# A change to a kernel

A Trainium2 kernel in Tile for eight cores. Each change is traced through the code before it is run; then its result is given, and at the end why.

## The inputs

From the reference program:

~~~python
D_MODEL = 2048
BATCH = 1
SEQ = 512
DEPTH = 2
CONV_CH = 1024
CONV_GROUPS = 8
CONV_K = 31
MLA_HEADS = 8
QK_NOPE = 128
QK_ROPE = 64
V_HEAD = 128
Q_RANK = 512
KV_RANK = 512
ROPE_BASE = 10000.0
Q_BLOCK = 128
MLA_WIDTH = MLA_HEADS * V_HEAD
HGRN_HEADS = 16
HGRN_EXPAND = 128
HGRN_FDIM = HGRN_HEADS * HGRN_EXPAND
HGRN_HEAD_V = D_MODEL // HGRN_HEADS
HGRN_CHUNK = 64
EPS = 1e-6
N_EVEN = (DEPTH + 1) // 2
N_ODD = DEPTH // 2
EVEN_MIX = CONV_CH + MLA_WIDTH
EVEN_IN = 3 * CONV_CH + Q_RANK + KV_RANK + QK_ROPE + MLA_WIDTH
ODD_IN = 2 * HGRN_FDIM + 2 * D_MODEL
kernel_name = "hybrid_conv_mla_hgrn2_gated"
_drawn_inputs = setup_float32
def setup_float32(seed: int = 0) -> dict:
    key = jax.random.key(0)
    ks = jax.random.split(key, 18)
    def nrm(k, shape, scale):
        return jax.random.normal(k, shape, jnp.float32) * scale
    def gain(k, shape):
        return 1.0 + 0.02 * jax.random.normal(k, shape, jnp.float32)
    return {
        "x": nrm(ks[0], (BATCH, SEQ, D_MODEL), 1.0),
        "ev_norm_g": gain(ks[1], (N_EVEN, D_MODEL)),
        "ev_w_in": nrm(ks[2], (N_EVEN, D_MODEL, EVEN_IN), D_MODEL ** -0.5),
        "conv_w": nrm(ks[3], (N_EVEN, CONV_K, CONV_CH), CONV_K ** -0.5),
        "conv_b": nrm(ks[4], (N_EVEN, CONV_CH), 0.02),
        "conv_ln_g": gain(ks[5], (N_EVEN, CONV_CH)),
        "conv_ln_b": nrm(ks[6], (N_EVEN, CONV_CH), 0.02),
        "mla_q_norm_g": gain(ks[7], (N_EVEN, Q_RANK)),
        "mla_w_uq": nrm(ks[8], (N_EVEN, Q_RANK, MLA_HEADS, QK_NOPE + QK_ROPE), Q_RANK ** -0.5),
        "mla_kv_norm_g": gain(ks[9], (N_EVEN, KV_RANK)),
        "mla_w_ukv": nrm(ks[10], (N_EVEN, KV_RANK, MLA_HEADS, QK_NOPE + V_HEAD), KV_RANK ** -0.5),
        "ev_w_out": nrm(ks[11], (N_EVEN, EVEN_MIX, D_MODEL), EVEN_MIX ** -0.5),
        "od_norm_g": gain(ks[12], (N_ODD, D_MODEL)),
        "od_w_in": nrm(ks[13], (N_ODD, D_MODEL, ODD_IN), D_MODEL ** -0.5),
        "hgrn_lb_logits": nrm(ks[14], (DEPTH, HGRN_FDIM), 0.5),
        "hgrn_norm_g": gain(ks[15], (N_ODD, HGRN_HEAD_V)),
        "od_w_out": nrm(ks[16], (N_ODD, D_MODEL, D_MODEL), D_MODEL ** -0.5),
        "final_norm_g": gain(ks[17], (D_MODEL,)),
    }
def setup_float32(seed=0):
    import zlib
    import numpy as np
    out = dict(_drawn_inputs(seed))
    spreads = {}
    factors = {'ev_norm_g': 4.98,
     'conv_b': 12.136,
     'conv_ln_g': 27.148,
     'conv_ln_b': 27.199,
     'mla_q_norm_g': 8.0,
     'mla_kv_norm_g': 8.0,
     'od_norm_g': 8.511,
     'hgrn_norm_g': 37.979,
     'final_norm_g': 7.983}
    for name, (base, spread) in spreads.items():
        noise = np.random.default_rng([zlib.crc32(name.encode()), seed]).standard_normal(out[name].shape)
        drawn = base * np.exp(spread * noise) if base else spread * noise
        out[name] = __import__('jax').numpy.asarray(drawn.astype(out[name].dtype))
    for name, factor in factors.items():
        out[name] = (out[name] * factor).astype(out[name].dtype)
    return out
def setup_inputs():
    return {k: jnp.asarray(v).astype(jnp.bfloat16) for k, v in setup_float32(0).items()}
~~~

## The kernel

This version passes the check below. Parts that the changes do not touch are left out, as marked.

~~~python
from contextlib import ExitStack
import numpy as np
from concourse import mybir
import concourse.bass as bass
F32 = mybir.dt.float32
BF = mybir.dt.bfloat16
U16 = mybir.dt.uint16
F16 = mybir.dt.float16
ALU = mybir.AluOpType
ACT = mybir.ActivationFunctionType
AX = mybir.AxisListType
R8 = ("core_a", "core_b", "hbm")
# ... lines 13 to 28 left out
def _consts():
    p = np.arange(128)
    ident = np.eye(128, dtype=np.float32)
    ones = np.ones((128, 128), np.float32)
    center = ident - 1.0 / 128
    neg = np.where(p[None, :] > p[:, None], -1e30, 0.0).astype(np.float32)
    dup = (p[:, None] % 64 == p[None, :] % 64).astype(np.float32)
    bfc = np.concatenate([ident, neg, dup], axis=1)
    inv = 1.0 / (10000.0 ** (np.arange(0, 64, 2, dtype=np.float32) / np.float32(64)))
    ang = np.arange(512, dtype=np.float32)[None, :] * inv.astype(np.float32)[:, None]
    cs = np.concatenate([np.cos(ang), np.cos(ang), -np.sin(ang), np.sin(ang)], axis=0)
# ... lines 40 to 44 left out
    f32c = np.concatenate([cs, pair] + own, axis=1).astype(np.float32)
    f16c = np.concatenate([ident, ones, center, perm], axis=1)
# ... lines 47 to 50 left out
    mk = np.concatenate([m.astype(np.float32) for m in masks], axis=1)
    return bfc, f32c, f16c, mk
def kernel(tc, ins, outs):
    nc = tc.nc
    V, S, G, T = nc.vector, nc.scalar, nc.gpsimd, nc.tensor
# ... lines 56 to 66 left out
    with tc.sbuf_pool(name="pp", bufs=1) as P, tc.psum_pool(name="ps", bufs=1) as PS, ExitStack() as es:
        es1 = ExitStack()
        P1 = es1.enter_context(tc.sbuf_pool(name="p1", bufs=1))
        K = es1.enter_context(tc.sbuf_pool(name="k1", bufs=2))
        def pmm(name="mm"):
            return PS.tile([128, 512], F32, name=name, tag="mm", bufs=6)
        def ptp(name="tp", dt=BF):
            return PS.tile([128, 512 if dt == F32 else 1024], dt, name=name, tag="tp", bufs=2)
        mhalf = P.tile([128, 1], F32, name="mhalf")
        G.memset(mhalf[:], -0.5)
        def rpow(ap):
            G.tensor_tensor(ap, ap, mhalf[:].to_broadcast(list(ap.shape)), op=ALU.pow)
# ... lines 79 to 87 left out
        f16c = P.tile([128, 512], F16, name="f16c")
        ident, neg, dup = (bfc[:, i * 128:(i + 1) * 128] for i in range(3))
        cs = f32c[:]
        identh, onesh, centerh, permh = (f16c[:, i * 128:(i + 1) * 128] for i in range(4))
        rows = P1.tile([128, 128], BF, name="rows")
        rowg = P1.tile([16, 128], BF, name="rowg")
        xh = P1.tile([128, 1024], BF, name="xh")
        wA = [P1.tile([128, 16, 128], BF, name=f"wA{i}") for i in range(5)]
# ... lines 96 to 102 left out
        csx = P1.tile([128, 72], F32, name="csx")
        def loadA_part(i, off, p0, p1):
            for h in range(2):
                nc.sync.dma_start(out=wA[i][:, h * 8 + 2 * p0:h * 8 + 2 * p1, :],
                                  in_=W_in[bass.ds(h * 1024 + p0 * 256, (p1 - p0) * 256), bass.ds(pid * 128 + off, 128)].rearrange("(k p) c -> p k c", p=128))
# ... lines 108 to 117 left out
        junk = P1.tile([128, 1024], BF, name="junk")
        S.activation(junk[:, 0:768], xh[:, 0:768], ACT.Square, accum_out=ss0[:, 0:1])
        V.tensor_tensor(junk[:, 768:1024], xh[:, 768:1024], xh[:, 768:1024], op=ALU.mult)
        V.tensor_reduce(ss0[:, 1:2], junk[:, 768:1024], axis=AX.X, op=ALU.add)
# ... lines 122 to 131 left out
        rowb = P1.tile([7, 128], BF, name="rowb")
# ... lines 133 to 137 left out
        pst = pmm("pst")
        T.matmul(pst[:, 0:2], lhsT=dupf[:], rhs=ss0[:, 0:2], start=True, stop=True)
        V.tensor_scalar(ss0[:, 2:3], pst[:, 1:2], pst[:, 0:1], 2048 * EPS, op0=ALU.add, op1=ALU.add)
        rpow(ss0[:, 2:3])
        dg0 = P1.tile([128, 128], F16, name="dg0")
        V.tensor_scalar(dg0[:], permh, ss0[:, 2:3], 2048 ** 0.5, op0=ALU.mult, op1=ALU.mult)
        vpg = ptp("vpg")
        T.transpose(vpg[:, 0:16], rowg[:], ident[0:16, 0:16])
        g_ev = P.tile([128, 16], F32, name="g_ev")
        V.tensor_copy(g_ev[:], vpg[:, 0:16])
        mineH = [P1.tile([128, 256], F16, name=f"mineH{p}") for p in range(4)]
        evH = [P1.tile([128, 8, 256], F16, name=f"evH{p}") for p in range(4)]
        hps = [pmm(f"hps{b}") for b in range(4)]
        for j in range(8):
            T.matmul(hps[j // 2][:, (j % 2) * 128:(j % 2 + 1) * 128], lhsT=xh[:, j * 128:(j + 1) * 128], rhs=dg0[:], start=True, stop=True)
        for p in range(4):
            V.tensor_tensor(
                mineH[p][:].rearrange("p (j h t) -> p j h t", j=2, h=2),
                hps[p][:, 0:256].rearrange("p (j h t) -> p j h t", j=2, h=2),
                g_ev[:].rearrange("p (h j) -> p j h", h=2)[:, 2 * p:2 * p + 2, :].unsqueeze(3).to_broadcast([128, 2, 2, 64]), op=ALU.mult)
        warm = ptp("warm", F32)
        for _ in range(5):
# ... lines 160 to 171 left out
        wkp = P1.tile([128, 16, 64], BF, name="wkp")
        nc.sync.dma_start(out=wkp[:], in_=W_in[:, 4096:4160].rearrange("(k p) c -> p k c", p=128))
        loadA(4, 2048)
        wuq = P1.tile([128, 4, 192], BF, name="wuq")
        nc.sync.dma_start(out=wuq[:], in_=ins["mla_w_uq"][0, :, 0, :].rearrange("(k p) c -> p k c", p=128))
        wukv = P1.tile([128, 4, 256], BF, name="wukv")
# ... lines 178 to 182 left out
        wB = [P.tile([128, 16, 256], BF, name=f"wB{i}") for i in range(4)]
# ... lines 184 to 195 left out
            V.tensor_copy(f32_cols(t, c, n), src)
        def get_ss(dst, t, c, n, lo=0, hi=8):
            V.tensor_reduce(dst, f32_cols(t, c, n)[:, lo:hi, :].rearrange("p r b -> p b r"), axis=AX.X, op=ALU.add)
        for t_ in kbs[0] + qbs[0] + kbs[1] + qbs[1] + Adiag:
            V.tensor_copy(t_[0:1, 0:1], mineH[3][0:1, 0:1])
            G.memset(t_[:], 0.0)
        def gemmA(i, part=range(16), ps=None):
            ps = ps or pmm(f"psA{i}")
            for n_ in part:
                p, jj, h = KORD[n_]
                T.matmul(ps[:].rearrange("p (r t) -> p r t", r=8), lhsT=wA[i][:, kidx(p, jj, h), :],
                         rhs=evH[p][:, :, (jj * 2 + h) * 64:(jj * 2 + h + 1) * 64], start=(n_ == 0), stop=(n_ == 15))
            return ps
        LW = 512 + 64 + 8
        mineL = P1.tile([128, LW], F16, name="mineL")
        ps = gemmA(0, range(4))
# ... lines 212 to 233 stand in the diff
        der = P.tile([128, 48], F32, name="der")
# ... lines 235 to 248 stand in the diff
        V.tensor_copy(wkr[:, :, 64:96], wkp[:, :, 32:64])
        V.tensor_copy(wkr[:, :, 96:128], wkp[:, :, 0:32])
        ps_g = gemmA(2)
        ops = {}
        def op(name):
            def reg(f):
                ops[name] = f
                return f
            return reg
        D = {}
        kp0 = P1.tile([128, 64], BF, name="kp0")
        evL = P1.tile([128, 8, LW], F16, name="evL")
        @op("Mpk")
        def _():
            D["pk"] = pk = pmm("pk")
            for n_, (p, jj, h) in enumerate(KORD):
                T.matmul(pk[:, 0:64], lhsT=wkr[:, kidx(p, jj, h), :], rhs=mineH[p][:, (jj * 2 + h) * 64:(jj * 2 + h + 1) * 64], start=(n_ == 0), stop=(n_ == 15))
        @op("Mvpb")
        def _():
            D["vpb"] = ptp("vpb")
            T.transpose(D["vpb"][:, 0:7], rowb[:], ident[0:7, 0:7])
        @op("Mkp0")
        def _():
            V.tensor_tensor(kp0[:], D["pk"][:, 0:64], csx[:, 0:64], op=ALU.mult)
        @op("Mdupm")
        def _():
            T.matmul(pss[:, 64:128], lhsT=dup, rhs=kp0[:], start=True, stop=True)
        @op("MmLc")
        def _():
            S.copy(mineL[:, 512:576], pss[:, 64:128])
            bcast(evL[:], mineL[:], "evL")
        @op("MpcA")
        def _():
            paced(wA[3][0:1, 0, 0:1], mineL[0:1, 575:576], wA[3][:], W_in[:, bass.ds(pid * 128 + 4160, 128)].rearrange("(k p) c -> p k c", p=128))
            nc.sync.dma_start(out=xr[:], in_=x[:, bass.ds(pid * 256, 256)].rearrange("(b p) c -> p b c", p=128))
            nc.sync.dma_start(out=wo1[:], in_=ins["ev_w_out"][0].rearrange("(k p) c -> p k c", p=128))
            nc.sync.dma_start(out=mk[:], in_=mk_d[:].rearrange("p (m c) -> p m c", m=6))
            nc.sync.dma_start(out=wB[1][:], in_=srcB(2048))
            nc.sync.dma_start(out=wB[0][:], in_=srcB(0))
        @op("Mtg")
        def _():
            D["tg"] = K.tile([128, 512], F32, name="tg", tag="tg", bufs=1)
            S.activation(D["tg"][:], ps_g[:], ACT.Tanh, scale=0.5)
# ... lines 292 to 343 stand in the diff
        @op("Mlb1")
        def _():
            V.tensor_tensor(der[:, 36:38], vec[:, 44:46], vec[:, 46:48], op=ALU.subtract)
        @op("Mlb2")
        def _():
            S.activation(der[:, 38:40], der[:, 36:38], ACT.Tanh, scale=0.5)
        @op("Mlb3")
        def _():
            V.tensor_scalar(lbm1, der[:, 38:40], 1.0, -0.5, op0=ALU.add, op1=ALU.mult)
            V.tensor_scalar(oml, der[:, 38:40], 1.0, 0.5, op0=ALU.add, op1=ALU.mult)
        saz = P1.tile([128, 512], F32, name="saz")
        @op("Maz0")
        def _():
            D["z"] = gemmA(4, range(2))
        @op("Maz1")
        def _():
            gemmA(4, range(2, 16), D["z"])
        @op("Mtzz")
        def _():
            D["tz"] = K.tile([128, 512], F32, name="tz", bufs=1)
            S.activation(D["tz"][:], D["z"][:], ACT.Tanh, scale=0.5)
        @op("Msaz")
        def _():
            V.scalar_tensor_tensor(saz[:], D["tz"][:], 1.0, D["z"][:], op0=ALU.add, op1=ALU.mult)
        @op("Mpc0")
        def _():
            D["c"] = [pmm("ps_c0")]
            for b in range(2):
                T.matmul(D["c"][0][:, b * 128:(b + 1) * 128], lhsT=yb[:, b * 128:(b + 1) * 128], rhs=centerh, start=True, stop=True)
        @op("Mpc1")
        def _():
            D["c"].append(pmm("ps_c1"))
            for b in range(2):
                T.matmul(D["c"][1][:, b * 128:(b + 1) * 128], lhsT=yb[:, (b + 2) * 128:(b + 3) * 128], rhs=centerh, start=True, stop=True)
        ln_sb = K.tile([128, 512], F16, name="ln_sb", bufs=1)
        ln_ss = K.tile([128, 8], F32, name="ln_ss", bufs=1)
        @op("Msq")
        def _():
# ... lines 382 to 384 left out
            G.tensor_scalar(ln_ss[:, 4:8], ln_ss[:, 0:4], 1.0 / 128, EPS, op0=ALU.mult, op1=ALU.add)
            rpow(ln_ss[:, 4:8])
        @op("Mlsb")
        def _():
            for a in (1, 0):
                V.tensor_copy(ln_sb[:, a * 256:(a + 1) * 256], D["c"][a][:, 0:256])
        @op("Mdgl")
        def _():
            D["ldg"] = []
            for c in range(4):
                dg = K.tile([128, 128], F16, name="dgl", bufs=4)
                V.tensor_scalar(dg[:], identh, ln_ss[:, 4 + c:5 + c], None, op0=ALU.mult)
                D["ldg"].append(dg)
        @op("Mlnn")
        def _():
            D["yn"] = o = pmm("ln_n")
            for c in range(4):
                T.matmul(o[:, c * 128:(c + 1) * 128], lhsT=ln_sb[:, c * 128:(c + 1) * 128], rhs=D["ldg"][c][:], start=True, stop=True)
        y2 = K.tile([128, 512], F32, name="y2", bufs=1)
        ty = K.tile([128, 512], F32, name="ty", bufs=1)
        mineA = P1.tile([128, 512], BF, name="mineA")
        evA = P.tile([128, 8, 512], BF, name="evA")
        @op("My2")
        def _():
            S.activation(y2[:], D["yn"][:], ACT.Identity, scale=der[:, 40:41], bias=der[:, 41:42])
        @op("Mty")
        def _():
            S.activation(ty[:], D["yn"][:], ACT.Tanh, scale=lng2, bias=lnb2)
        @op("Ms1")
        def _():
            D["s1"] = K.tile([128, 512], F32, name="s1", tag="tg", bufs=1)
            V.tensor_tensor(D["s1"][:], y2[:], saz[:], op=ALU.mult)
        @op("MmA")
        def _():
            V.scalar_tensor_tensor(mineA[:], ty[:], 1.0, D["s1"][:], op0=ALU.add, op1=ALU.mult)
            bcast(evA[:], mineA[:], "evA")
        wrot = P1.tile([128, 4, 128], BF, name="wrot")
# ... lines 422 to 425 left out
        kpT = P1.tile([128, 512], F16, name="kpT")
        qT = P1.tile([128, 512], F16, name="qT")
        qpT = P1.tile([128, 512], F16, name="qpT")
        kT = P1.tile([128, 512], F16, name="kT")
        vM = P1.tile([128, 4, 128], F16, name="vM")
        @op("Mwrot")
        def _():
            V.tensor_copy(wrot[:, :, 0:64], wuq[:, :, 128:192])
            V.tensor_copy(wrot[:, :, 64:96], wuq[:, :, 160:192])
            V.tensor_copy(wrot[:, :, 96:128], wuq[:, :, 128:160])
        @op("Mssl")
        def _():
            get_ss(ssl[:, 1, :], evL, 576, 4, 4, 8)
            get_ss(ssl[:, 0, :], evL, 576, 4, 0, 4)
            G.tensor_scalar(rk[:], ssl[:, 1, :], 1.0 / 512, EPS, op0=ALU.mult, op1=ALU.add)
            rpow(rk[:])
            G.tensor_scalar(rq[:], ssl[:, 0, :], 192.0 / 512, 192 * EPS, op0=ALU.mult, op1=ALU.add)
            rpow(rq[:])
        @op("MkpT")
        def _():
            V.tensor_copy(kpT[:].rearrange("p (r t) -> p r t", r=8), evL[:, :, 512:576])
        @op("Mdgk")
        def _():
            D["dgk"] = []
            for b in range(4):
                dg = K.tile([128, 128], F16, name="dgk", bufs=4)
                V.tensor_scalar(dg[:], identh, rk[:, b:b + 1], None, op0=ALU.mult)
                D["dgk"].append(dg)
        @op("Mrkps")
        def _():
            D["rkps"] = pmm("rk_ps")
            for b in range(4):
                T.matmul(D["rkps"][:, b * 128:(b + 1) * 128], lhsT=onesh, rhs=D["dgk"][b][:], start=True, stop=True)
        @op("Mrkbc")
        def _():
            S.copy(rkb[:], D["rkps"][:])
        def projT(w, slot0):
            ps = pmm("pproj")
            for k in range(4):
                T.matmul(ps[:], lhsT=w(k), rhs=evL[:, slot0 + k, 0:512], start=(k == 0), stop=(k == 3))
            return ps
        @op("MkTp")
        def _():
            D["kTp"] = projT(lambda k: wukv[:, k, 0:128], 4)
        @op("MkT")
        def _():
            V.tensor_tensor(kT[:], D["kTp"][:], rkb[:], op=ALU.mult)
        @op("Mpq")
        def _():
            D["pq"] = projT(lambda k: wuq[:, k, 0:128], 0)
        @op("MqT")
        def _():
            S.copy(qT[:], D["pq"][:])
        @op("Mpqp")
        def _():
            D["pqp"] = projT(lambda k: wrot[:, k, :], 0)
        @op("MqpT")
        def _():
            V.tensor_tensor(qpT[:], D["pqp"][:], cs, op=ALU.mult)
        @op("Mpsv")
        def _():
            D["psv"] = psv = pmm("psv")
# ... lines 488 to 490 left out
        @op("MvM")
        def _():
            for i in range(4):
                S.activation(vM[:, i, :], D["psv"][:, i * 128:(i + 1) * 128], ACT.Copy, scale=rk[:, i:i + 1])
        sbz = P1.tile([128, 512], F32, name="sbz")
# ... lines 496 to 498 left out
        pes = [K.tile([128, 512], F16, name=f"pe{i}", bufs=1) for i in range(4)]
        pTs = {}
        def attn(i):
# ... lines 502 to 505 left out
            def _():
                D["sc", i] = ps = pmm("ps_s")
                T.matmul(ps[:, 0:n], lhsT=qT[:, tok], rhs=kT[:, 0:n], start=True, stop=False)
                T.matmul(ps[:, 0:n], lhsT=qpT[:, tok], rhs=kpT[:, 0:n], start=False, stop=False)
                T.matmul(ps[:, i * 128:n], lhsT=ident, rhs=neg, start=False, stop=True)
            @op(f"Mmx{i}")
            def _():
                V.reduce_max(mx[:, 0:1], D["sc", i][:, 0:n], axis=AX.X)
                V.tensor_scalar(mx[:, 1:2], mx[:, 0:1], rq[:, i:i + 1], -1.0, op0=ALU.mult, op1=ALU.mult)
            @op(f"Me{i}")
            def _():
                S.activation(pe[:, 0:n], D["sc", i][:, 0:n], ACT.Exp, scale=rq[:, i:i + 1], bias=mx[:, 1:2], accum_out=mx[:, 2:3])
            @op(f"Msn{i}")
            def _():
                V.reciprocal(mx[:, 3:4], mx[:, 2:3])
                V.tensor_scalar(pe[:, 0:n], pe[:, 0:n], mx[:, 3:4], None, op0=ALU.mult)
            @op(f"Mpt{i}")
            def _():
                D["pt", i] = tp = ptp("tpP", F16)
                for j in range(i + 1):
                    T.transpose(tp[:, j * 128:(j + 1) * 128], pe[:, j * 128:(j + 1) * 128], identh)
            @op(f"MpT{i}")
            def _():
                pTs[i] = K.tile([128, n], F16, name=f"pT{i}", bufs=1)
                (S.copy if i % 2 == 0 else V.tensor_copy)(pTs[i][:], D["pt", i][:, 0:n])
            @op(f"Mpv{i}")
            def _():
                h = i // 2
                if ("o", h) not in D:
                    D["o", h] = pmm("ps_o")
# ... lines 536 to 539 left out
        def bz(a):
# ... lines 541 to 547 left out
            def _():
                D["bz", a] = pmm(f"ps_bz{a}")
                mm(range(8))
            @op(f"Mbz{a}b")
            def _():
                mm(range(8, 16))
            @op(f"Mtz{a}")
            def _():
                D["tb", a] = K.tile([128, 256], F32, name=f"tb{a}", bufs=1)
                S.activation(D["tb", a][:], D["bz", a][:, 0:256], ACT.Tanh, scale=0.5)
            @op(f"Msbz{a}")
            def _():
                V.scalar_tensor_tensor(sbz[:, cols], D["tb", a][:], 1.0, D["bz", a][:, 0:256], op0=ALU.add, op1=ALU.mult)
            @op(f"MmB{a}")
            def _():
                V.scalar_tensor_tensor(mineB[a][:], D["o", a][:, 0:256], 0.5, sbz[:, cols], op0=ALU.mult, op1=ALU.mult)
                bcast(evB[a][:], mineB[a][:], f"evB{a}")
# ... lines 565 to 567 left out
        @op("MdumA")
        def _():
            S.activation(dum[:, 0:1], ty[:, 0:1], ACT.Sigmoid, scale=0.0)
# ... lines 571 to 573 left out
        def xhalf(h):
            def mm(m, ks):
                for k in ks:
                    rhs = evA[:, k, h * 256:(h + 1) * 256] if k < 8 else evB[h][:, k - 8, :]
                    T.matmul(px[h, m][:, 0:256], lhsT=wo1[:, k, m * 128:(m + 1) * 128], rhs=rhs, start=False, stop=(k == 15), skip_group_check=True)
            def group(m):
                @op(f"Mxr{h}{m}")
                def _():
                    px[h, m] = pmm(f"ps_x{m}")
                    for b in range(2):
                        T.matmul(px[h, m][:, b * 128:(b + 1) * 128], lhsT=xr[:, h * 2 + b, m * 128:(m + 1) * 128], rhs=ident, start=(b == 0), stop=False, skip_group_check=True)
                @op(f"Mlo{h}{m}")
                def _():
                    mm(m, range(8))
                @op(f"Mhi{h}{m}")
                def _():
                    mm(m, range(8, 16))
                @op(f"Mxm{h}{m}")
                def _():
                    V.tensor_scalar(m1[h][m][:, 0:256], px[h, m][:, 0:256], g_od[:, m:m + 1], None, op0=ALU.mult)
                @op(f"Mxq{h}{m}")
                def _():
                    S.activation(sq1[h][:, m * 256:(m + 1) * 256], px[h, m][:, 0:256], ACT.Square)
            group(0)
            group(1)
            @op(f"Mss{h}")
            def _():
                D["ss", h] = ps = pmm("pss1")
                for b in range(2):
                    for m in range(2):
                        T.matmul(ps[:, b:b + 1], lhsT=sq1[h][:, m * 256 + b * 128:m * 256 + (b + 1) * 128], rhs=onesh[:, 0:1], start=(m == 0), stop=(m == 1))
            @op(f"Mpss{h}")
            def _():
                put_ss(m1[h][1], 256, D["ss", h][:, 0:2], 2)
            for m in range(2):
                ops[f"Mex{h}{m}"] = lambda m=m: bcast(ev1[h][m][:], m1[h][m][:], f"ev1_{h}{m}")
            @op(f"Mkeep{h}")
            def _():
                for m in range(2):
                    S.copy(x1b[h][:, m * 256:(m + 1) * 256], px[h, m][:, 0:256])
# ... lines 614 to 635 stand in the diff
            ops.pop(n_)()
        man.close()
        es1.close()
        PP = P
        P = es.enter_context(tc.sbuf_pool(name="p2", bufs=1, reuse_waits="tile"))
        K = es.enter_context(tc.sbuf_pool(name="k2", bufs=2, reuse_waits="tile"))
        man.enter_context(tc.manual_schedule(engines={ET.PE, ET.Activation, ET.DVE, ET.SP}))
        x1b = [P.tile([128, 512], BF, name=f"x1b{h}") for h in range(2)]
        ev1 = [[P.tile([128, 8, 256 + 4 * m], BF, name=f"ev1_{h}{m}") for m in range(2)] for h in range(2)]
        def v4(ap, d):
            return ap.rearrange("p (n d) -> p n d", d=d)
        def hv(ap):
            return ap.rearrange("p (a t) -> p a t", a=2)
        wo2 = P.tile([128, 16, 256], BF, name="wo2")
        gfin = P.tile([128, 256], BF, name="gfin")
        vtok = P.tile([128, 4, 256], BF, name="vtok")
# ... lines 652 to 656 left out
        @op("Wlate")
        def _():
            paced(wB[2][0:1, 0, 0:1], m1[1][1][0:1, 259:260], wB[2][:], srcB(4096))
            nc.sync.dma_start(out=wB[3][:], in_=srcB(6144))
            nc.sync.dma_start(out=wo2[:], in_=ins["od_w_out"][0].rearrange("(k p) c -> p k c", p=128))
            nc.sync.dma_start(out=gfin[:], in_=ins["final_norm_g"][:].partition_broadcast(128))
        def rb2(h):
            return st[h]["rb"][:].unsqueeze(1).to_broadcast([128, 2, 256])
        def dbl(buf, w, right, mul):
            b = v4(buf, 2 * w)
            sl = slice(w, 2 * w) if right else slice(0, w)
            V.tensor_tensor(b[:, :, sl], b[:, :, sl], mul.unsqueeze(2).to_broadcast([128, 512 // (2 * w), w]), op=ALU.mult)
        epst = P.tile([128, 1], F32, name="epst")
        G.memset(epst[:], EPS)
# ... lines 671 to 673 left out
        def half(h):
# ... lines 675 to 677 left out
            def _():
# ... lines 679 to 681 left out
                G.tensor_scalar(r[:], ssx[:], 1.0 / 2048, EPS, op0=ALU.mult, op1=ALU.add)
                rpow(r[:])
                d["ep"] = P.tile([128, 2], F32, name=f"ep{h}")
                G.tensor_scalar(d["ep"][:], ssx[:], EPS / 2048, EPS * EPS, op0=ALU.mult, op1=ALU.add)
            @op(f"dg{h}")
            def _():
                d["dgs"] = []
                for b in range(2):
                    dg = K.tile([128, 128], F16, name="dg", bufs=4)
# ... lines 691 to 693 left out
            def _():
                d["rps"] = pmm("r_ps")
                for b in range(2):
                    T.matmul(d["rps"][:, b * 128:(b + 1) * 128], lhsT=onesh, rhs=d["dgs"][b][:], start=True, stop=True)
            @op(f"rb{h}")
            def _():
                d["rb"] = P.tile([128, 256], F32, name=f"r1_bc{h}")
                S.copy(d["rb"][:], d["rps"][:, 0:256])
            def gemmB(c, sec):
                @op(f"{c}{h}a")
                def _():
                    d[c] = pmm(f"psB{sec}")
                    mm(0)
                @op(f"{c}{h}b")
                def _():
                    mm(1)
                def mm(m):
                    for hd in range(2):
                        for r in range(8):
                            T.matmul(d[c][:, hd * 256:(hd + 1) * 256], lhsT=wB[sec][:, r * 2 + m, hd * 128:(hd + 1) * 128],
                                     rhs=ev1[h][m][:, r, 0:256], start=(m == 0 and hd == 0 and r == 0), stop=(m == 1 and r == 7), skip_group_check=True)
# ... lines 715 to 717 left out
            def _():
                d["xf"] = K.tile([128, 512], F32, name="xf", bufs=1)
                V.tensor_tensor(hv(d["xf"][:]), hv(d["f"][:]), rb2(h), op=ALU.mult)
            @op(f"kg{h}")
            def _():
                d["KG"] = K.tile([128, 512], F32, name="KG", bufs=2)
                S.activation(d["KG"][:], d["xf"][:], ACT.Sigmoid, scale=-1.0)
            @op(f"f1{h}")
            def _():
                f1 = K.tile([128, 512], F32, name="f1", bufs=2)
                for hd in range(2):
                    S.activation(f1[:, hd * 256:(hd + 1) * 256], d["KG"][:, hd * 256:(hd + 1) * 256], ACT.Identity, scale=lbm1[:, hd:hd + 1], bias=1.0)
                d["tot"] = {1: f1}
            @op(f"kl{h}")
            def _():
                d["kl"] = K.tile([128, 512], BF, name="kl0", bufs=2)
                S.copy(d["kl"][:], d["KG"][:])
# ... lines 735 to 741 left out
            def _():
                d["ql1"] = K.tile([128, 512], BF, name="ql1", bufs=2)
                S.copy(d["ql1"][:], d["QF"][:])
            @op(f"ql0{h}")
            def _():
                d["ql0"] = K.tile([128, 512], BF, name="ql0", bufs=2)
                for hd in range(2):
                    cols = slice(hd * 256, (hd + 1) * 256)
                    S.activation(d["ql0"][:, cols], d["q"][:, cols], ACT.Copy, scale=oml[:, hd:hd + 1])
            def tots(w):
                return d["tot"][w][:].rearrange("p (n d) -> p n d", d=2)
            def levels(w):
                @op(f"t{h}_{w}")
                def _():
                    tv = tots(w // 2)
                    d["tot"][w] = K.tile([128, 512 // w], F32, name=f"tot{w}", bufs=2)
                    V.tensor_tensor(d["tot"][w][:], tv[:, :, 0], tv[:, :, 1], op=ALU.mult)
                @op(f"K{h}_{w}")
                def _():
                    dbl(d["KG"][:], w // 2, False, tots(w // 2)[:, :, 1])
                @op(f"kb{h}_{w}")
                def _():
                    if w == 256:
                        S.copy(K256[:], d["KG"][:])
                    else:
                        S.copy(v4(kbs[h][lv(w)][:], 2 * w)[:, :, 0:w], v4(d["KG"][:], 2 * w)[:, :, 0:w])
                @op(f"Q{h}_{w}")
                def _():
                    dbl(d["QF"][:], w // 2, True, tots(w // 2)[:, :, 0])
                @op(f"qb{h}_{w}")
                def _():
                    if w == 256:
                        S.copy(Q256[:], d["QF"][:])
                    else:
                        S.copy(v4(qbs[h][lv(w)][:], 2 * w)[:, :, w:2 * w], v4(d["QF"][:], 2 * w)[:, :, w:2 * w])
            for w in (2, 4, 8, 16, 32, 64, 128, 256):
                levels(w)
            def tiles(w):
                @op(f"L{h}_{w}")
                def _():
                    kl = d["kl"] if w < 2 else kbs[h][lv(w)]
                    ql = d[f"ql{w}"] if w < 2 else qbs[h][lv(w)]
                    d["L", w] = ps = pmm("ps_A")
                    for c in range(4):
                        if w == 64:
                            T.matmul(ps[0:64, c * 64:(c + 1) * 64], lhsT=kl[:, c * 128:c * 128 + 64], rhs=ql[:, c * 128 + 64:(c + 1) * 128], start=True, stop=True)
                        else:
                            T.matmul(ps[:, c * 128:(c + 1) * 128], lhsT=kl[:, c * 128:(c + 1) * 128], rhs=ql[:, c * 128:(c + 1) * 128], start=True, stop=True)
                @op(f"T{h}_{w}")
                def _():
                    A4, p4 = v4(Adiag[h][:], 128), v4(d["L", w][:], 128)
                    if w <= 16:
                        V.copy_predicated(A4, mk[:, w.bit_length(), :].unsqueeze(1).to_broadcast([128, 4, 128]), p4)
                    elif w == 64:
                        S.copy(A4[0:64, :, 64:128], d["L", w][0:64, 0:256].rearrange("p (c t) -> p c t", c=4))
                    else:
                        for o in range(0, 128, 2 * w):
                            S.copy(A4[o:o + w, :, o + w:o + 2 * w], p4[o:o + w, :, o + w:o + 2 * w])
# ... lines 800 to 802 left out
            def _():
                d["L128"] = pmm("ps_A128")
                for hd in range(2):
                    T.matmul(d["L128"][:, hd * 128:(hd + 1) * 128], lhsT=kbs[h][6][:, hd * 256:hd * 256 + 128], rhs=qbs[h][6][:, hd * 256 + 128:hd * 256 + 256], start=True, stop=True)
            @op(f"T{h}_128")
            def _():
                S.copy(A128[h][:], d["L128"][:, 0:256])
            def blocks(b):
                i = h * 2 + b
                @op(f"i{h}{b}")
                def _():
                    d["i", b] = ps = pmm("ps_i")
                    for m in range(2):
                        for r in range(8):
                            T.matmul(ps[:, 0:256], lhsT=ev1[h][m][:, r, b * 128:(b + 1) * 128], rhs=wB[2][:, r * 2 + m, :],
                                     start=(m == 0 and r == 0), stop=(m == 1 and r == 7))
                @op(f"v{h}{b}")
                def _():
                    S.activation(vtok[:, i, :], d["i", b][:, 0:256], ACT.Copy, scale=d["r"][:, b:b + 1])
                @op(f"g{h}{b}")
                def _():
                    d["g", b] = ps = pmm("ps_g")
                    for m in range(2):
                        for r in range(8):
                            T.matmul(ps[:, 0:256], lhsT=ev1[h][m][:, r, b * 128:(b + 1) * 128], rhs=wB[3][:, r * 2 + m, :],
                                     start=(m == 0 and r == 0), stop=(m == 1 and r == 7))
                @op(f"sg{h}{b}")
                def _():
                    d["gt", b] = K.tile([128, 256], F32, name="gate", bufs=4)
                    S.activation(d["gt", b][:], d["g", b][:, 0:256], ACT.Sigmoid, scale=d["r"][:, b:b + 1])
                @op(f"gt{h}{b}")
                def _():
                    V.scalar_tensor_tensor(d["gt", b][:], d["g", b][:, 0:256], d["r"][:, b:b + 1], d["gt", b][:], op0=ALU.mult, op1=ALU.mult)
                @op(f"o{h}{b}")
                def _():
                    d["o", b] = ps = pmm("ps_oh")
                    for hd in range(2):
# ... lines 840 to 847 left out
                        for n_, (l_, r_) in enumerate(terms):
                            T.matmul(ps[:, vs], lhsT=l_, rhs=r_, start=(n_ == 0), stop=(n_ == len(terms) - 1))
                @op(f"s{h}{b}")
                def _():
# ... lines 852 to 855 left out
                    G.tensor_scalar(so[:, 2:4], so[:, 0:2], 1.0 / 128, d["ep"][:, b:b + 1], op0=ALU.mult, op1=ALU.add)
# ... lines 857 to 859 left out
                    d["on", b] = on = K.tile([128, 256], BF, name="on", bufs=4)
# ... lines 861 to 864 left out
                def _():
                    d["tr", b] = tp = ptp("tpo")
                    for hd in range(2):
                        T.transpose(tp[:, hd * 128:(hd + 1) * 128], d["on", b][:, hd * 128:(hd + 1) * 128], ident)
                @op(f"m{h}{b}")
                def _():
                    V.tensor_scalar(m2[i][:], d["tr", b][:, 0:256], ghn, None, op0=ALU.mult)
                    bcast(ev2[i][:], m2[i][:], f"ev2_{i}")
# ... lines 873 to 876 left out
        def far(hd):
            @op(f"L256{hd}")
            def _():
                st[0]["L256", hd] = ps = pmm("ps_A256")
                for s_ in range(2):
                    T.matmul(ps[:, s_ * 256:(s_ + 1) * 256], lhsT=K256[:, hd * 256 + s_ * 128:hd * 256 + (s_ + 1) * 128], rhs=Q256[:, hd * 256:(hd + 1) * 256], start=True, stop=True)
            @op(f"A256{hd}")
            def _():
                S.copy(A256[:, hd, :, :], st[0]["L256", hd][:].rearrange("p (s t) -> p s t", s=2))
# ... lines 886 to 888 left out
        def project(i, c0, c1):
            h, b = i // 2, i % 2
            ps = pmm("ps_f")
            for m in range(2):
                lo, hi = max(c0, m * 128), min(c1, (m + 1) * 128)
                if lo < hi:
                    T.matmul(ps[:, lo - c0:hi - c0], lhsT=x1b[h][:, m * 256 + b * 128:m * 256 + (b + 1) * 128], rhs=ident[:, lo - m * 128:hi - m * 128], start=(lo == c0), stop=False, skip_group_check=True)
            for k in range(16):
                T.matmul(ps[:, 0:c1 - c0], lhsT=ev2[i][:, k // 2, (k % 2) * 128:(k % 2 + 1) * 128], rhs=wo2[:, k, c0:c1], start=False, stop=(k == 15), skip_group_check=True)
            return ps
        def final(i, names, width):
# ... lines 900 to 905 left out
                def _():
                    d[a] = project(i, a * width, (a + 1) * width)
                @op(f"jf{nm}")
                def _():
                    jf = K.tile([128, 256], BF, name="jf")
                    S.activation(jf[:, 0:width], d[a][:, 0:width], ACT.Square, accum_out=f32_cols(mf, width, 1))
                @op(f"mf{nm}")
                def _():
                    V.tensor_tensor(mf[:, 0:width], d[a][:, 0:width], gfin[:, a * width:(a + 1) * width], op=ALU.mult)
                @op(f"ms{nm}")
                def _():
                    bcast(ef[:, a, :, :], mf[:, :], f"ef{nm}")
# ... lines 918 to 921 left out
            def _():
                V.tensor_reduce(rf[:], ef[:].bitcast(F32)[:, :, :, width // 2:width // 2 + 1].rearrange("p a r b -> p b (a r)"), axis=AX.X, op=ALU.add)
            @op(f"fb{i}")
            def _():
                G.tensor_scalar(rf[:], rf[:], 1.0 / 2048, EPS, op0=ALU.mult, op1=ALU.add)
                rpow(rf[:])
            def store(r0, r1, src):
                nc.sync.dma_start(out=out[i * 128:(i + 1) * 128, r0 * 256:r1 * 256].rearrange("p (r c) -> p r c", c=256), in_=src)
            if n == 1:
                @op(f"fc{i}")
                def _():
                    of = ef[:, 0, :, 0:256]
                    V.tensor_scalar(of, of, rf[:], None, op0=ALU.mult)
                    store(0, 8, of)
            else:
                of = P.tile([128, 8, 256], BF, name="of")
# ... lines 938 to 953 left out
~~~

## The check

Each version is built for the chip and then run in the instruction-level simulator with its race detector on. The run must end, and the outputs must be finite and agree with the reference within bounds. A version can fail by a data race, a semaphore race, a deadlock, NaN or inf, wrong values, a read of memory that it has not written, or a refusal by the build. The simulator fills memory that was never written with NaN and refuses most reads of bytes that still belong to an earlier tile. Tile gives a tile its slot at its first write; tiles of one tag take their slots in the order in which the code first writes them, while other ready work may be reordered; a deadlock over slots is found when the kernel is built. The race detector takes semaphore waits and drains, with what follows from them, as order. Queue order serves between TensorE's matmuls and transposes, except in the row-tile case below; on another engine it does not order a compute instruction's write after an earlier compute instruction's read, whatever the distance. It also counts as data races, when nothing orders them, two engines on one PSUM bank and 32-partition quadrant, reads included; two matmuls from different row tiles of one tiling mode into one bank and quadrant; and two Pool instructions in which different Q7 cores both read or both write the same 16 partitions, the cores being counted from each operand's start partition. A wait on an engine's compute instruction covers its earlier compute instructions. Most reads of SBUF or PSUM bytes last written under another tensor's name are refused, padding included.

## Change 1, to the kernel above

~~~diff
--- before.py
+++ after.py
@@ -212,22 +212,30 @@
         ps_v = gemmA(1, range(4))
         gemmA(0, range(4, 8), ps)
         gemmA(1, range(4, 8), ps_v)
+        gemmA(0, range(8, 16), ps)
         vps = ptp("vps")
         T.transpose(vps[:, 0:42], rows[0:42, :], ident[0:42, 0:42])
         vec = P.tile([128, 64], F32, name="vec")
         V.tensor_copy(vec[:, 0:42], vps[:, 0:42])
-        NT = 18
-        cwh = P.tile([128, 31], F32, name="cwh")
+        cwb = P1.tile([128, 32], BF, name="cwb")
+        V.memset(cwb[:, 31:32], 0.0)
+        V.tensor_scalar(cwb[:, 0:31], vps[:, 0:31], 0.5, None, op0=ALU.mult)
+        ident4 = P1.tile([128, 32], BF, name="ident4")
+        with nc.allow_low_precision("sums of zeros and a one"):
+            V.tensor_reduce(ident4[:], ident.rearrange("p (i c) -> p c i", i=4), axis=AX.X, op=ALU.add)
         cw, cb, lng, lnb = vec[:, 0:31], vec[:, 31:32], vec[:, 32:33], vec[:, 33:34]
         g_od, ghn = vec[:, 42:44], vec[:, 48:49]
         gl = P.tile([128, 9], F32, name="gl")
         V.tensor_tensor(gl[:, 1:9], vec[:, 34:42], csx[:, 64:72], op=ALU.mult)
         V.tensor_reduce(gl[:, 0:1], gl[:, 1:9], axis=AX.X, op=ALU.add)
-        gemmA(0, range(8, 16), ps)
         sqL = K.tile([128, 512], BF, name="sqL", bufs=1)
         S.activation(sqL[:], ps[:], ACT.Square)
         V.tensor_scalar(mineL[:, 0:512], ps[:], gl[:, 0:1], None, op0=ALU.mult)
         gemmA(1, range(8, 16), ps_v)
+        cwr = ptp("cwr", F32)
+        for j in range(4):
+            for i in range(4):
+                T.matmul(cwr[32 * i:32 * i + 32, 8 * j:8 * j + 8], lhsT=ident[32 * j:32 * j + 32, 32 * j:32 * j + 32], rhs=cwb[32 * j:32 * j + 32, 8 * i:8 * i + 8], start=True, stop=True, skip_group_check=True)
         pss = pmm("pssL")
         for b in range(4):
             T.matmul(pss[:, b:b + 1], lhsT=sqL[:, b * 128:(b + 1) * 128], rhs=onesh[:, 0:1], start=True, stop=True)
@@ -235,14 +243,11 @@
         lng2, lnb2, lbm1, oml = der[:, 31:32], der[:, 32:33], der[:, 34:36], der[:, 42:44]
         V.tensor_scalar(der[:, 31:33], vec[:, 32:34], 0.5, None, op0=ALU.mult)
         V.tensor_scalar(der[:, 40:42], vec[:, 32:34], 0.25, None, op0=ALU.mult)
-        diags = P1.tile([128, NT, 128], BF, name="diags")
-        def tap(j):
-            V.tensor_scalar(diags[:, j, :], ident, cw[:, j:j + 1], 0.5, op0=ALU.mult, op1=ALU.mult)
-        V.tensor_scalar(cwh[:], cw, 0.5, None, op0=ALU.mult)
-        u = P1.tile([128, 544], F16, name="u")
+        diags = P1.tile([128, 32, 32], BF, name="diags")
+        u = P1.tile([128, 552], F16, name="u")
         V.memset(u[:, 0:32], 0.0)
-        for j in range(16):
-            tap(j)
+        V.memset(u[:, 544:552], 0.0)
+        V.tensor_tensor(diags[:], cwr[:, 0:32].unsqueeze(2).to_broadcast([128, 32, 32]), ident4[:].unsqueeze(1).to_broadcast([128, 32, 32]), op=ALU.mult)
         put_ss(mineL, 576, pss[:, 0:4], 4)
         wkr = P1.tile([128, 16, 128], BF, name="wkr")
         V.tensor_copy(wkr[:, :, 0:64], wkp[:])
@@ -292,52 +297,39 @@
         @op("Mu")
         def _():
             V.scalar_tensor_tensor(u[:, 32:544], D["tg"][:], 1.0, ps_v[:], op0=ALU.add, op1=ALU.mult)
-        @op("MdgA")
-        def _():
-            for j in range(16, NT):
-                tap(j)
-        acc = P1.tile([128, 512], F16, name="acc")
-        gacc = P1.tile([128, 512], F16, name="gacc")
-        NG, NA = 0, 8
-        pv_ = [wB[2 + i][:].rearrange("p k c -> p (k c)").bitcast(F16) for i in range(2)]
-        prod = [pv_[j // 8][:, j % 8 * 512:(j % 8 + 1) * 512] for j in range(NG + NA)]
-        def tapD(j):
-            @op(f"Mtap{j - NT - NG - NA}")
-            def _():
-                us = u[:, 2 + j:2 + j + 512]
-                if j == NT + NG + NA:
-                    V.tensor_scalar(acc[:], us, cwh[:, j:j + 1], None, op0=ALU.mult)
+        U = P1.tile([128, 4, 520], F16, name="U")
+        def spread(j):
+            @op(f"MU{j}")
+            def _():
+                D["U", j] = ps = pmm("ps_U")
+                if j == 0:
+                    D["Ut"] = ptp("ps_Ut", F32)
+                lhsT = ident[32 * j:32 * j + 32, 32 * j:32 * j + 32]
+                for i in range(4):
+                    T.matmul(ps[32 * i:32 * i + 32, :], lhsT=lhsT, rhs=u[32 * j:32 * j + 32, 2 + 8 * i:514 + 8 * i], start=True, stop=True, skip_group_check=True)
+                for i in range(4):
+                    T.matmul(D["Ut"][32 * i:32 * i + 32, 8 * j:8 * j + 8], lhsT=lhsT, rhs=u[32 * j:32 * j + 32, 514 + 8 * i:522 + 8 * i], start=True, stop=True, skip_group_check=True)
+            @op(f"MUc{j}")
+            def _():
+                if j % 2:
+                    V.tensor_copy(U[:, j, 0:512], D["U", j][:])
                 else:
-                    V.scalar_tensor_tensor(acc[:], us, cwh[:, j:j + 1], acc[:], op0=ALU.mult, op1=ALU.add)
-        def tapA(j):
-            @op(f"Mpr{j}")
-            def _():
-                S.activation(prod[j], u[:, 2 + NT + j:2 + NT + j + 512], ACT.Copy, scale=cwh[:, NT + j:NT + j + 1])
-            if j >= NG:
-                @op(f"Madd{j}")
-                def _():
-                    V.tensor_tensor(acc[:], acc[:], prod[j], op=ALU.add)
-            elif j:
-                @op(f"Mga{j}")
-                def _():
-                    G.tensor_tensor(gacc[:], prod[0] if j == 1 else gacc[:], prod[j], op=ALU.add)
-        if NG:
-            @op("Mgm")
-            def _():
-                V.tensor_tensor(acc[:], acc[:], gacc[:], op=ALU.add)
-        for j in range(NG + NA):
-            tapA(j)
-        for j in range(NT + NG + NA, 31):
-            tapD(j)
+                    S.copy(U[:, j, 0:512], D["U", j][:])
+        for j in range(4):
+            spread(j)
+        @op("MUd")
+        def _():
+            V.tensor_copy(U[:, :, 512:520], D["Ut"][:, 0:32].rearrange("p (j m) -> p j m", j=4))
         @op("Mconv")
         def _():
             D["y"] = ps_y = pmm("ps_y")
-            for j in range(NT):
-                T.matmul(ps_y[:], lhsT=diags[:, j, :], rhs=u[:, 2 + j:2 + j + 512], start=(j == 0), stop=(j == NT - 1))
+            for m in range(8):
+                for j in range(4):
+                    T.matmul(ps_y[32 * j:32 * j + 32, :], lhsT=diags[:, 8 * j + m, :], rhs=U[:, j, m:m + 512], start=(m == 0), stop=(m == 7), skip_group_check=True)
         yb = K.tile([128, 512], F16, name="yb", bufs=1)
         @op("Myb")
         def _():
-            V.scalar_tensor_tensor(yb[:], D["y"][:], cb, acc[:], op0=ALU.add, op1=ALU.add)
+            V.tensor_scalar(yb[:], D["y"][:], cb, None, op0=ALU.add)
         @op("Mvc")
         def _():
             V.tensor_copy(vec[:, 42:49], D["vpb"][:, 0:7])
@@ -614,22 +606,21 @@
         xhalf(0)
         xhalf(1)
         order = """
-            Mpk MdgA Mtg Maz0 Mkp0 Mu Mdupm Maz1 MmLc Mwrot Mpr5 MpcA Mtap0 Mpr3 Mtap4 Mpr0 Madd3 Mpr2 Mtap1 Mpr6 Madd2 Madd0 Mconv
-            Mtzz Mtap3 Mpr7 Msaz Mpr1 Madd7 Mpr4 Madd5 Madd6 Madd4 Mtap2 Mssl Madd1 MkpT Mpqp Myb Mdgk Mpc0 Mpc1 Mvpb Msq MkTp MqpT
-            Mvc Mlb1 Mrkps Mlb2 Mlsb Mpq Mrkbc Mlb3 MkT Mpsv MqT Mdgl Msc1 Mlnn Mmx1 Msc3 My2 Msc0 Mmx3 Mbz1a Mty Ms1 MvM Mbz1b Mmx0
-            MmA Me0 Msc2 Me1 Msn0 Mtz1 Mmx2 Mpt0 Mbz0a MpT0 Msn1 Me2 Msbz1 Mpt1 Mbz0b Me3 MpT1 Msn2 Mpv0 Msn3 Mpt2 Mtz0 Mxr01 Mpv1
-            MpT2 Mxr00 Mpt3 Msbz0 MdumA Mxr11 Mpv2 MpT3 Mlo01 MmB0 Mlo00 Mpv3 Mlo11 MmB1 @switch Mhi01 Mhi00 Mxq01 Mxm01 Mhi11 Mxm00
-            Mex00 Mxq00 Mxr10 Mss0 Mkeep0 Mlo10 Mpss0 Mex01 Mxq11 Mxm11 Mhi10 f0a Mxm10 Mex10 Mxq10 st0 Mkeep1 Mss1 f0b Mpss1 Mex11
-            Wlate dg0 q0a st1 row0 dg1 q0b rb0 xf0 kg0 row1 f1a rb1 f10 kl0 QF0 f1b K0_2 ql00 t0_2 t0_4 kb0_2 t0_8 ql10 K0_4 t0_16
-            kb0_4 Q0_2 g11 xf1 qb0_2 K0_8 kg1 Q0_4 kb0_8 t0_32 t0_64 f11 t0_128 K0_16 L0_1 L0_0 q1a sg11 t1_2 kl1 T0_1 kb0_16 T0_0
-            qb0_4 K0_32 L0_4 Q0_8 kb0_32 q1b gt11 qb0_8 K0_64 Q0_16 kb0_64 T0_4 qb0_16 K0_128 Q0_32 L0_16 kb0_128 L0_8 QF1 qb0_32
-            i01 T0_8 ql11 T0_16 ql01 Q1_2 Q0_64 L0_32 v01 L1_0 t1_4 i11 qb0_64 t1_8 T1_0 qb1_2 Q0_128 Q1_4 qb0_128 t1_16 K1_2 qb1_4
-            t1_32 L0_128 t1_64 L0_2 v11 K0_256 i00 T0_128 T0_2 kb1_2 Q1_8 T0_32 K1_4 t1_128 kb1_4 qb1_8 L1_2 kb0_256 L1_4 Q1_16 g00
-            T1_4 qb1_16 v00 Q1_32 T1_2 qb1_32 Q1_64 L0_64 K1_8 g01 qb1_64 sg00 Q1_128 kb1_8 qb1_128 K1_16 T0_64 Q1_256 kb1_16 o01
-            K1_32 sg01 L1_16 o00 i10 gt01 s00 T1_16 kb1_32 qb1_256 K1_64 s01 gt00 L2560 on00 v10 L1_32 L2561 A2560 tr00 L1_8 kb1_64
-            m00 L1_1 A2561 L1_64 T1_1 g10 T1_8 K1_128 T1_64 on01 T1_32 kb1_128 o10 sg10 tr01 L1_128 s10 p0 m01 gt10 T1_128 on10 o11
-            jf0 tr10 p1 s11 m10 mf0 ms0 on11 jf1 tr11 p2 m11 mf1 ms1 fa0 fb0 jf2 p3a mf2 fc0 ms2 p3b jf3a fa1 mf3a ms3a fb1 jf3b fa2
-            fc1 fb2 mf3b fc2 ms3b fa3 fb3 fc3a fc3b
+            Mpk Mtg Maz0 Mkp0 Mu Mdupm Maz1 MmLc Mwrot MpcA MU0 MU1 MU2 MU3 MUc0 MUc1 MUc2 MUc3 MUd Mconv Mtzz Msaz Mssl MkpT Mpqp
+            Myb Mdgk Mpc0 Mpc1 Mvpb Msq MkTp MqpT Mvc Mlb1 Mrkps Mlb2 Mlsb Mpq Mrkbc Mlb3 MkT Mpsv MqT Mdgl Msc1 Mlnn Mmx1 Msc3 My2
+            Msc0 Mmx3 Mbz1a Mty Ms1 MvM Mbz1b Mmx0 MmA Me0 Msc2 Me1 Msn0 Mtz1 Mmx2 Mpt0 Mbz0a MpT0 Msn1 Me2 Msbz1 Mpt1 Mbz0b Me3
+            MpT1 Msn2 Mpv0 Msn3 Mpt2 Mtz0 Mxr01 Mpv1 MpT2 Mxr00 Mpt3 Msbz0 MdumA Mxr11 Mpv2 MpT3 Mlo01 MmB0 Mlo00 Mpv3 Mlo11 MmB1
+            @switch Mhi01 Mhi00 Mxq01 Mxm01 Mhi11 Mxm00 Mex00 Mxq00 Mxr10 Mss0 Mkeep0 Mlo10 Mpss0 Mex01 Mxq11 Mxm11 Mhi10 f0a Mxm10
+            Mex10 Mxq10 st0 Mkeep1 Mss1 f0b Mpss1 Mex11 Wlate dg0 q0a st1 row0 dg1 q0b rb0 xf0 kg0 row1 f1a rb1 f10 kl0 QF0 f1b K0_2
+            ql00 t0_2 t0_4 kb0_2 t0_8 ql10 K0_4 t0_16 kb0_4 Q0_2 g11 xf1 qb0_2 K0_8 kg1 Q0_4 kb0_8 t0_32 t0_64 f11 t0_128 K0_16 L0_1
+            L0_0 q1a sg11 t1_2 kl1 T0_1 kb0_16 T0_0 qb0_4 K0_32 L0_4 Q0_8 kb0_32 q1b gt11 qb0_8 K0_64 Q0_16 kb0_64 T0_4 qb0_16
+            K0_128 Q0_32 L0_16 kb0_128 L0_8 QF1 qb0_32 i01 T0_8 ql11 T0_16 ql01 Q1_2 Q0_64 L0_32 v01 L1_0 t1_4 i11 qb0_64 t1_8 T1_0
+            qb1_2 Q0_128 Q1_4 qb0_128 t1_16 K1_2 qb1_4 t1_32 L0_128 t1_64 L0_2 v11 K0_256 i00 T0_128 T0_2 kb1_2 Q1_8 T0_32 K1_4
+            t1_128 kb1_4 qb1_8 L1_2 kb0_256 L1_4 Q1_16 g00 T1_4 qb1_16 v00 Q1_32 T1_2 qb1_32 Q1_64 L0_64 K1_8 g01 qb1_64 sg00 Q1_128
+            kb1_8 qb1_128 K1_16 T0_64 Q1_256 kb1_16 o01 K1_32 sg01 L1_16 o00 i10 gt01 s00 T1_16 kb1_32 qb1_256 K1_64 s01 gt00 L2560
+            on00 v10 L1_32 L2561 A2560 tr00 L1_8 kb1_64 m00 L1_1 A2561 L1_64 T1_1 g10 T1_8 K1_128 T1_64 on01 T1_32 kb1_128 o10 sg10
+            tr01 L1_128 s10 p0 m01 gt10 T1_128 on10 o11 jf0 tr10 p1 s11 m10 mf0 ms0 on11 jf1 tr11 p2 m11 mf1 ms1 fa0 fb0 jf2 p3a mf2
+            fc0 ms2 p3b jf3a fa1 mf3a ms3a fb1 jf3b fa2 fc1 fb2 mf3b fc2 ms3b fa3 fb3 fc3a fc3b
         """.split()
         cut = order.index("@switch")
         for n_ in order[:cut]:
~~~

### Trace

**Step 1. The hunks.**
- Hunk 1: `gemmA(0, range(8, 16), ps)` moves ahead of the `vps` transpose. `NT` and `cwh` go. New SBUF tiles are `cwb` [128,32] BF and `ident4` [128,32] BF. New PSUM tile `cwr` (tag "tp", F32, [128,512]) is written by 16 matmuls with K=32, M=32, N=8.
- Hunk 2: `diags` becomes [128,32,32]. `u` grows to 552 columns with a tail memset. One broadcast multiply of `cwr` and `ident4` fills `diags`.
- Hunk 3: the tap ops, `acc`, `gacc` and `prod` (views of `wB[2]`) go. New are `U` [128,4,520], four `ps_U` tiles (tag "mm"), one `Ut` tile (tag "tp"), the copies `MUc0..3` and `MUd`, a tiled `Mconv`, and `Myb` without `acc`.
- Hunk 4: the order list carries `MU0..3 MUc0..3 MUd Mconv`.

**Step 2. `cwb`, `ident4`.** `vps[:, 0:31]` is written by the transpose of `rows[0:42]`. Both of its readers are on VectorE. Column 31 of `cwb` is memset, so all 32 columns are written. `ident.rearrange("p (i c) -> p c i", i=4)` gives [128,32,4], and the sum over i is 1 where p%32 == c. The bf16 sum sits inside `allow_low_precision`, which answers the low-precision check.

**Step 3. Operands of the `cwr` loop.** `lhsT=ident[32j:32j+32, 32j:32j+32]` and `rhs=cwb[32j:32j+32, 8i:8i+8]` both start at partition 32j, and the output starts at 32i. The Trainium skill, "TensorE: Matmul & The Clock Gate", says the row tile comes from the operands' start partition and the column tile from the output's, at 0/32/64/96. These operands meet that rule. The tile position is (32j, 32i).

**Step 4. The `cwr` loop by hand.**
- j=0, i=0: row tile 0, quadrant 0, columns 0:8.
- j=0, i=3: row tile 0, quadrant 3, columns 0:8.
- j=1, i=0: row tile 32, quadrant 0, columns 8:16.
- j=2, i=1: row tile 64, quadrant 1, columns 16:24.
- j=3, i=3: row tile 96, quadrant 3, columns 24:32.

`cwr` is 512 fp32, one 2 KiB bank. Each quadrant of that bank is written by row tiles 0, 32, 64 and 96, all in the 32×32 tiling mode.

Does anything order (j=0,i=0) before (j=1,i=0)? They write disjoint columns, so neither has a data dependency on the other. Both read `cwb` and `ident`, and any wait for those is already met at the first matmul. No other engine touches `cwr` between them, since the `diags` multiply comes after all 16. The loop has no wait or drain. `skip_group_check=True` names a check on accumulation groups and adds no order.

Only queue order remains, and the check excludes queue order across row tiles. The Trainium skill, "PSUM — Partial Sum Buffer", states that different row tiles cannot use one bank at the same time, that software must synchronise them, and that such writes into one bank and quadrant were measured to raise the collision error at 4 or more fp32 columns. These write 8. This is a bank conflict between the first and fifth matmul of the loop, present on every schedule.

**Step 5. Flags in `cwr`.** Every matmul has `start=True, stop=True`. Each clears the bits of its quadrant and overwrites its own columns, and nothing accumulates. The content is cwr[32i+c, 8j+m] = cwb[32j+c, 8i+m]. `cwr[:, 0:32]` is fully written before the `diags` multiply, which has a single PSUM input. diags[32i+c, 8j+m, c'] is then half the weight of tap 8i+m for channel 32j+c, on the diagonal c = c'.

**Step 6. `spread(j)`.** Each `ps_U` tile receives one row tile j and four column tiles, so those four writes go to different quadrants of a bank of their own. The highest read of `u` is `514 + 8*3 : 522 + 8*3` = 538:546. That is below 552, and 544:552 is memset. Columns 0:32 are memset and 32:544 come from `Mu`, which precedes `MU0`.

`D["Ut"]` is allocated once, at j == 0. `MU0` writes quadrants 0–3, columns 0:8, from row tile 0. `MU1` writes the same quadrants, columns 8:16, from row tile 32. The first matmul of `MU1` could carry a slot wait, but that wait would be on the slot's earlier user and not on the `Ut` matmuls of `MU0`. This is a second instance of the step 4 conflict, met later.

**Step 7. `Mconv` values and flags.** The output is y[32j+c, t] = Σ over i, m of ½·w[ch, 8i+m]·u[ch, 2+8i+m+t]. The old form was u[2+tap+t] over 31 taps. Tap 31 has weight 0 and reads finite values. The largest column is m+512 = 519 exclusive, within the 520 of `U`, which `MUc` and `MUd` fill completely. K is 128, so there is one row group. The four groups sit in separate quadrants, so each `start=(m == 0)` clears only its own bits. The arithmetic matches the old form.

**Step 8. "mm" slots, bufs=6.** First writes run `ps`, `ps_v`, `pss`, `ps_g`, `pk`, `z`. `ps` ends at the `mineL` scale, `ps_g` at `Mtg`, `pk` at `Mkp0`, `ps_v` at `Mu` and `pss` at `MmLc`. At `MU0` only `z` is live, until `Msaz`. Four `ps_U` tiles and `z` make 5, and `ps_y` makes 6. `MUc` has freed four slots before `Mpqp`, so no cycle forms.

**Step 9. "tp" slots, bufs=2.** `vps` is freed by VectorE reads that do not depend on `cwr`. `cwr` is freed at the `diags` multiply, and `Ut` at `MUd`, before `Mvpb`. The uses of `warm` are in left-out lines 160–171.

**Step 10. Removed blocks and space.** The `prod` writes into `wB[2]` go. Its later DMA in `Wlate` writes the tile whole, so nothing read the old contents. In SBUF, `U` adds 4160 B per partition. `diags` falls from 4608 to 2048 B and `acc` and `gacc` (1024 B each) go, so SBUF use does not grow. `MUc` reads each `ps_U` bank from a single engine.

**Step 11. Weighing.** Shapes, initialisation, values and slot counts close in steps 2, 5, 7, 8 and 9. The operand rule in step 3 gives no printed ground for a refusal by the build. The certain fault is in step 4: matmuls from four row tiles go into one bank and quadrant of `cwr` with only queue order between them. The `Ut` writes in step 6 repeat it later. The forecast is a data race, reported first at the `cwr` loop between j=0 and j=1.

Verdict before the run: it fails with a data race (chance of passing: 7 in 100).

### Result

The version failed with a data race.

~~~text
concourse.bass_interp.WorkerRaceCondition: Worker process crashed during simulation: 1 (exit code 1), 2 (exit code 1), 3 (exit code 1), 4 (exit code 1), 5 (exit code 1), 6 (exit code 1), 7 (exit code 1), 8 (exit code 1)
Worker 1 raised bass_rust.PsumBankConflict: PSUM bank conflict (core 0): PE WRITE(cwr_361) and the earlier PE WRITE(cwr_361) both use PSUM bank 7, partitions 0-31, and nothing orders them: the earlier instruction is PE instruction #97 and engine PE is only synchronized with PE instructions through #79. PSUM collision: two Tensor Engine matmuls from different row tiles (stationary operands at SBUF partitions 0 and 32, tiling mode 32x32) write the same PSUM bank quadrant (partitions 0-31 and 0-31) without ordering. The PE array runs different row tiles of one tiling mode concurrently; on trn2 th [cut]
Prior Instruction I-362 :  PE Matmult wait:S[DVE_88]>=44 out=[dt.float32@cwr_361_set:[[512, 32], [1, 8]]] in=[dt.bfloat16@cwb_342_set:[[32, 32], [1, 8]], dt.bfloat16@bfc_110_set:[[384, 32], [1, 32]]] start_tensor_calc=True stop_tensor_calc=True tile_size=(32, 32) tile_position=(0, 0) ldweights=False  layer=timed_kernel
Current Instruction I-366 :  PE Matmult out=[dt.float32@cwr_361_set+8:[[512, 32], [1, 8]]] in=[dt.bfloat16@cwb_342_set+1024:[[32, 32], [1, 8]], dt.bfloat16@bfc_110_set+12320:[[384, 32], [1, 32]]] start_tensor_calc=True stop_tensor_calc=True tile_size=(32, 32) tile_position=(32, 0) ldweights=False  layer=timed_kernel
Prior Instruction Traceback:
File "kernel.py", line 238, in kernel
T.matmul(cwr[32 * i:32 * i + 32, 8 * j:8 * j + 8], lhsT=ident[32 * j:32 * j + 32, 32 * j:32 * j + 32], rhs=cwb[32 * j:32 * j + 32, 8 * i:8 * i + 8], start=True, stop=True, skip_group_check=True)
~~~

## Trying a fix

Step 4 found it: the prior I-362 is j=0, i=0 (row tile 0), the current I-366 j=1, i=0 (row tile 32), both in `cwr`, bank 7, partitions 0-31. Contracting over all 128 partitions leaves one row tile; step 6's `Ut` writes need the same.

~~~diff
--- before.py
+++ after.py
@@ -236,5 +236,5 @@
         for j in range(4):
             for i in range(4):
-                T.matmul(cwr[32 * i:32 * i + 32, 8 * j:8 * j + 8], lhsT=ident[32 * j:32 * j + 32, 32 * j:32 * j + 32], rhs=cwb[32 * j:32 * j + 32, 8 * i:8 * i + 8], start=True, stop=True, skip_group_check=True)
+                T.matmul(cwr[32 * i:32 * i + 32, 8 * j:8 * j + 8], lhsT=ident[:, 32 * j:32 * j + 32], rhs=cwb[:, 8 * i:8 * i + 8], start=True, stop=True, skip_group_check=True)
         pss = pmm("pssL")
         for b in range(4):
@@ -309,5 +309,5 @@
                     T.matmul(ps[32 * i:32 * i + 32, :], lhsT=lhsT, rhs=u[32 * j:32 * j + 32, 2 + 8 * i:514 + 8 * i], start=True, stop=True, skip_group_check=True)
                 for i in range(4):
-                    T.matmul(D["Ut"][32 * i:32 * i + 32, 8 * j:8 * j + 8], lhsT=lhsT, rhs=u[32 * j:32 * j + 32, 514 + 8 * i:522 + 8 * i], start=True, stop=True, skip_group_check=True)
+                    T.matmul(D["Ut"][32 * i:32 * i + 32, 8 * j:8 * j + 8], lhsT=ident[:, 32 * j:32 * j + 32], rhs=u[:, 514 + 8 * i:522 + 8 * i], start=True, stop=True, skip_group_check=True)
             @op(f"MUc{j}")
             def _():
~~~

Both loops now use row tile 0 alone, so queue order serves within each bank. The identity's 32 columns select the same rows; the other 96 products are zero times finite, written data. Slots and SBUF stay as built. Each `ps_U` bank keeps one row tile. What remains is anything unseen after the first stop: the 32-row matmuls at partition 96, or a fault in the new convolution order. That risk looks modest. Chance of passing: 85 in 100.

The patched version passed the check.

The run confirms the patch in the simulator; it was not run on a chip. It cures the fault: the matmuls in `cwr` and in `Ut` now share a row tile. It gives up the overlap of row tiles in those two places, while the `ps_U` matmuls keep their 32-row operands. No run tested the `Ut` line alone, so its need rests on the rule. No further place needs mending in the printed lines.

## Why change 1 failed

The rule that decides is in the message and in the Trainium skill, "PSUM — Partial Sum Buffer": different row tiles may not use one bank at the same time, and software must order them. Disjoint columns do not help. Before the change, the convolution took full-height operands, `diags[:, j, :]` and `u[:, 2 + j:2 + j + 512]`, so its matmuls stayed in one row tile and queue order served. A chip would be harmed: that page reports error 1004 at 4 or more fp32 columns, and these write 8.

The trace in hindsight. Step 4 decided it, and its pair of matmuls is the pair in the message. The result settles step 3's point that the build accepts these operands. Step 6's second conflict on `D["Ut"]` was not reached by the failing run, and the patched version changes that line too. The patched version otherwise keeps the lines of steps 2, 5, 7, 8 and 9, which supports those closures in the simulator. Step 9 rested on left-out lines for the uses of `warm`, and step 8 for any "mm" tiles allocated there.

To carry over. When a change slices `lhsT` and `rhs` to 32 partitions at varying starts, list row tile, PSUM tile and quadrant for each matmul. Two row tiles of one tiling mode that write one bank and quadrant, even in disjoint columns, need an order between them other than the queue's. Without one, give each row tile its own PSUM tile, or bring the matmuls into one row tile, for example with full-height operands.
